# A change to a kernel

A Trainium2 kernel in Tile. Each change is traced through the code before it is run; then its result is given, and at the end why.

## The inputs

From the reference program:

~~~python
D_MODEL = 1024
BATCH = 1
SEQ = 1024
DEPTH = 1
DEC_BATCH = 1
DEC_SEQ = 1024
PAST_LEN = 128
N_MEM = 256
DA_HEADS = 4
DA_DH = D_MODEL // 16
DA_DV = 2 * DA_DH
DA_W = DA_HEADS * DA_DV
CV_W = D_MODEL // 4
CONV_K = 3
MX_HEADS = 4
MX_DH = D_MODEL // 16
MX_W = MX_HEADS * MX_DH
MIX_W = DA_W + CV_W + MX_W
QK_W = 2 * DA_HEADS * DA_DH
SPLITS = (QK_W, QK_W, DA_W, DA_W, CV_W, CV_W, CV_W, CV_W, MX_W, MX_W)
IN_W = sum(SPLITS)
ROPE_THETA = 500000.0
ROT_DIM = DA_DH // 4
Q_BLOCK = 128
ALPHA = (2 * DEPTH) ** 0.25
BETA = (8 * DEPTH) ** -0.25
LN_EPS = 1e-5
kernel_name = "hybrid_diffattn_shortconv_memxattn_encoder"
_first_inputs = setup_inputs
_narrow_inputs = setup_inputs
~~~

The reference program's inputs, by name, type and shape:

~~~text
x_prompt: float32 [1, 1024, 1024]
x_sample: float32 [1, 1024, 1024]
mem_prompt: float32 [1, 256, 1024]
mem_sample: float32 [1, 256, 1024]
in_ln_g: float32 [1024]
in_ln_b: float32 [1024]
w_in: float32 [1, 1024, 3584]
w_mem_kv: float32 [1, 1024, 512]
lam_q1: float32 [1, 64]
lam_k1: float32 [1, 64]
lam_q2: float32 [1, 64]
lam_k2: float32 [1, 64]
subln_g: float32 [1, 128]
conv_w: float32 [1, 3, 256]
w_o: float32 [1, 1024, 1024]
ln_g: float32 [1, 1024]
ln_b: float32 [1, 1024]
~~~

## The kernel

This version passes the check below. Parts that the changes do not touch are left out, as marked.

~~~python
import heapq
import math
from contextlib import ExitStack
import numpy as np
import concourse.bass as bass
import concourse.tile as tile
from concourse import mybir
from concourse.masks import make_identity
from concourse._compat import with_exitstack
F32 = mybir.dt.float32
F32R = mybir.dt.float32r
AF = mybir.ActivationFunctionType
ALU = mybir.AluOpType
AX = mybir.AxisListType
PSUM = bass.MemoryType.PSUM
DRAM = bass.MemoryType.DRAM
P = 128
D = 1024
S = 1024
HS = 512
KB = D // P
H = 4
DH = 64
NMEM = 256
ROT = 16
THETA = 500000.0
ALPHA = 2.0 ** 0.25
EPS = 1e-5
LAM_INIT = 0.8 - 0.6 * math.exp(0.0)
QSCALE = DH ** -0.5
Q0, K0, V0, G0 = 0, 512, 1024, 1536
CB, CC, CH, CG = 2048, 2304, 2560, 2816
QM, GM = 3072, 3328
MKV = 3584
SETS = (("A", 1), ("B", 1), ("N", 6), ("V", 4), ("G", 4), ("CB", 2), ("CC", 2), ("CH", 2), ("CG", 2),
        ("QM", 2), ("GM", 2), ("MK", 2), ("MV", 2))
TILE = {}
# ... lines 38 to 40 left out
NT = len(TILE)
def column_order():
    hc = np.arange(8)[:, None] * DH
    tiles = []
# ... lines 45 to 53 left out
def rope_tables():
# ... lines 55 to 57 left out
    for i, f in enumerate((np.cos, np.sin)):
        t = f(ang).astype(np.float32).T
        full = np.tile(t, (16, 1))
# ... lines 61 to 64 left out
class Flow:
    def __init__(self):
        self.t, self.n, self.due = 0.0, 0, []
    def pe(self, ns):
        self.t += ns
        while self.due and self.due[0][0] <= self.t:
            heapq.heappop(self.due)[2]()
    def after(self, ns, fn):
        done = []
        def once():
            if not done:
                done.append(True)
                fn()
        self.n += 1
        heapq.heappush(self.due, (self.t + ns, self.n, once))
        return once
    def flush(self):
        while self.due:
            self.t = max(self.t, self.due[0][0])
            heapq.heappop(self.due)[2]()
@with_exitstack
def encoder(ctx, tc, x0, x1, xt1, memt, wt, wo, cols, lam4, rope, ln_rows, y0, y1):
    nc = tc.nc
    X, Y = (x0, x1), (y0, y1)
    fl = Flow()
    after = fl.after
    ctx.enter_context(tc.manual_schedule())
    pool = ctx.enter_context(tc.tile_pool(name="sb", bufs=1))
    dram = ctx.enter_context(tc.tile_pool(name="dr", bufs=1, space=DRAM))
    psS = ctx.enter_context(tc.tile_pool(name="psS", bufs=2, space=PSUM))
    psF = ctx.enter_context(tc.tile_pool(name="psF", bufs=2, space=PSUM))
    psT = ctx.enter_context(tc.tile_pool(name="psT", bufs=1, space=PSUM))
    psO = ctx.enter_context(tc.tile_pool(name="psO", bufs=1, space=PSUM))
    BUFS = dict(wraw=2, wh=2, wl=2, raw=2, kst=3, qraw=2, qd=3, vh=2, vl=2, e0=7, e1=2, th=2, tl=2,
                ev=4, gt=2, og=2, sq=1, rb=1, xt=2, cu=1, cy=1, cs=1, small=16)
    def sb(shape, dt, tag, name):
        return pool.tile(shape, dt, tag=tag, name=name, bufs=BUFS.get(tag, 1))
    dma = nc.sync.dma_start
    V, G, A, T = nc.vector, nc.gpsimd, nc.scalar, nc.tensor
    def hi_of(out, x, scale=1.0):
        G.tensor_scalar(out, x, scale, 1.0, op0=ALU.mult, op1=ALU.mult)
    def lo_of(out, x, hi, eng=None):
        (eng or V).tensor_tensor(out, x, hi.bitcast(F32), op=ALU.subtract)
    def flat(t, offset, ap):
        return bass.AP(tensor=t.tensor, offset=t.offset + offset, ap=ap)
    const = {}
    def constants():
        ident = const["ident"] = pool.tile([P, P], F32, name="ident")
        make_identity(nc, ident)
        ones = const["ones"] = pool.tile([P, 1], F32, name="ones")
        G.memset(ones, 1.0)
        mhalf = const["mhalf"] = pool.tile([P, 8], F32, name="mhalf")
        G.memset(mhalf, -0.5)
        ccol = const["ccol"] = pool.tile([P, 32], F32, name="ccol")
        dma(ccol, cols)
        lamt = const["lamt"] = sb([P, 4, DH], F32, "rb", "lamt")
        dma(lamt, flat(lam4, 0, [[0, P], [DH, 4], [1, DH]]))
    def small_constants():
        ccol, lamt = const["ccol"], const["lamt"]
        gain = const["gain"] = pool.tile([P, 1], F32, name="gain")
        V.tensor_scalar(gain, ccol[:, 22:23], 0.5 * (1.0 - LAM_INIT), None, op0=ALU.mult)
        cwh = const["cwh"] = pool.tile([P, 2, 3], F32, name="cwh")
        V.tensor_scalar(cwh, ccol[:, 16:22].rearrange("p (j k) -> p j k", j=2), 0.5, None, op0=ALU.mult)
        lpr = sb([P, 2, DH], F32, "sq", "lpr")
        V.tensor_tensor(lpr[:, 0], lamt[:, 0], lamt[:, 1], op=ALU.mult)
        V.tensor_tensor(lpr[:, 1], lamt[:, 2], lamt[:, 3], op=ALU.mult)
        ls = pool.tile([P, 2], F32, name="ls")
        V.reduce_sum(ls, lpr, axis=AX.X)
        le = pool.tile([P, 2], F32, name="le")
        A.activation(le, ls, AF.Exp)
        lam = const["lam"] = pool.tile([P, 1], F32, name="lam")
        V.tensor_scalar(lam, le[:, 0:1], le[:, 1:2], LAM_INIT, op0=ALU.subtract, op1=ALU.add)
    def dt_(shape, name):
        return dram.tile(shape, F32, name=name)
# ... lines 139 to 146 left out
    stats = [pool.tile([P, 8, 2], F32, name=f"st{g}") for g in range(2)]
    hT = {}
    def new_hT(half):
        for k in range(KB):
            for n in "hl":
                hT[n, k, half] = sb([P, HS], F32R, f"{n}{k}_{half}", f"hT{n}{k}_{half}")
    def row_stats(g, t, xt):
        st = stats[g]
        bs = sb([P, 2, 6], F32, "small", "bs")
        for j in range(2):
            V.bn_stats(bs[:, j, :], xt[:, j * HS:(j + 1) * HS])
        mv = sb([P, 2], F32, "small", "mv")
        V.bn_aggr(mv, bs)
        ve = sb([P, 1], F32, "small", "ve")
        G.tensor_scalar(ve, mv[:, 1:2], 1.0, EPS, op0=ALU.mult, op1=ALU.add)
        G.tensor_tensor(st[:, t, 1:2], ve, const["mhalf"][:, 0:1], op=ALU.pow)
        G.tensor_scalar(st[:, t, 0:1], mv[:, 0:1], -1.0, 1.0, op0=ALU.mult, op1=ALU.mult)
    def load_x():
        xs = []
        for t in range(8):
            x = sb([P, D], F32, "e0", "x")
            dma(x, X[0][t * P:(t + 1) * P, :])
            xs.append(x)
            if t == 3:
                weights_load(("A", 0))
                weights_load(("B", 0))
            yield xs
    def norm_tile(t, x):
        row_stats(0, t, x)
        st = stats[0]
        V.tensor_scalar(x, x, st[:, t, 0:1], st[:, t, 1:2], op0=ALU.add, op1=ALU.mult)
    def norm_transpose(half, xs):
        gcol, bcol = const["ccol"][:, 0:8], const["ccol"][:, 8:16]
        new_hT(half)
        for kb in range(KB):
            pt = psF.tile([P, HS], F32, tag="f", name="pt")
            for i in range(4):
                T.transpose(pt[:, i * P:(i + 1) * P], xs[4 * half + i][:, kb * P:(kb + 1) * P], const["ident"])
            hf = sb([P, HS], F32, "ev", "hf")
            A.activation(hf, pt, AF.Identity, bias=bcol[:, kb:kb + 1], scale=gcol[:, kb:kb + 1])
            hi_of(hT["h", kb, half], hf)
            lo_of(hT["l", kb, half], hf, hT["h", kb, half])
    def stats_step(t):
        x = sb([P, D], F32, "raw", "xs")
        dma(x, X[1][t * P:(t + 1) * P, :])
        def run():
            row_stats(1, t, x)
            if t == 7:
                for i in range(2):
                    after(2000, lambda i=i: dma(flat(st_d, i * S, [[1, P], [P, 8]]), stats[1][:, :, i]))
        after(5000, run)
    def second_norm(half, gap):
        gcol, bcol = const["ccol"][:, 0:8], const["ccol"][:, 8:16]
        rows = sb([P, 2, HS], F32, "cu" if half else "cy", "strow")
        dma(rows, flat(st_d, half * HS, [[0, P], [S, 2], [1, HS]]))
        new_hT(half)
        c = slice(half * HS, half * HS + HS)
        def step(kb):
            x = sb([P, HS], F32, "xt", "xt")
            dma(x, xt1[kb * P:(kb + 1) * P, c])
            hi, lo = hT["h", kb, half], hT["l", kb, half]
            after(2300, lambda: V.tensor_tensor(x, x, rows[:, 0], op=ALU.add))
            after(3000, lambda: G.tensor_tensor(x, x, rows[:, 1], op=ALU.mult))
            after(4100, lambda: A.activation(x, x, AF.Identity, bias=bcol[:, kb:kb + 1], scale=gcol[:, kb:kb + 1]))
            after(4800, lambda: hi_of(hi, x))
            after(5400, lambda: lo_of(lo, x, hi))
        for kb in range(KB):
            after(kb * gap, lambda kb=kb: step(kb))
    raws, split = {}, {}
    def weights_load(key):
        if key not in raws:
            raw = sb([P, D], F32, "wraw", "wraw")
            dma(raw, wt[TILE[key]])
            raws[key] = raw
    def weights_split(key):
        if key not in split:
            weights_load(key)
            raw = raws.pop(key)
            wh = sb([P, D], F32R, "wh", "wh")
            wl = sb([P, D], F32R, "wl", "wl")
            hi_of(wh, raw)
            lo_of(wl, raw, wh, G)
            split[key] = wh, wl
    class Fillers:
        def __init__(self, items):
            self.items = items
            self.i = self.k = 0
            self.tiles = [(it[0], it[1]) if it[0] != "do" else None for it in items]
        def done(self):
            return self.i >= len(self.items)
        def ahead(self, i):
            out = []
            for key in self.tiles[i:]:
                if key is not None and (not out or out[-1] != key):
                    out.append(key)
                if len(out) == 3:
                    break
            return out
        def step(self):
            while not self.done() and self.items[self.i][0] == "do":
                self.items[self.i][1]()
                self.i += 1
            if self.done():
                return False
            name, j, g, half = self.items[self.i]
            key = (name, j)
            if self.k == 0:
                keys = self.ahead(self.i)
                for old in [o for o in split if o not in keys[:2]]:
                    del split[old]
                for n in keys[:2]:
                    weights_split(n)
                if len(keys) > 2:
                    weights_load(keys[2])
                self.ps = psF.tile([P, HS], F32, tag="f", name=f"p{name}")
            wh, wl = split[key]
            kb, ps = self.k, self.ps
            k = slice(kb * P, (kb + 1) * P)
            if name in ("MK", "MV"):
                hh, hl = memh[kb][:, 0], memh[kb][:, 1]
            else:
                hh, hl = hT["h", kb, half], hT["l", kb, half]
            T.matmul(ps, wh[:, k], hh, start=kb == 0, stop=False)
            T.matmul(ps, wh[:, k], hl, start=False, stop=False)
            T.matmul(ps, wl[:, k], hh, start=False, stop=kb == KB - 1)
            self.k += 1
            if self.k == KB:
                self.i += 1
                self.k = 0
                EVAC[name](ps, j, g, half)
            fl.pe(650)
            return True
        def left(self):
            return sum(KB for it in self.items[self.i:] if it[0] != "do") - self.k
    def store(dst, src, ns=1500):
        after(ns, lambda: dma(dst, src))
    rot = {}
    def evac_a(ps, j, g, half):
        cs = sb([P, 2, HS], F32, "cs", "cs")
        dma(cs, rope[half])
        t = [sb([P, HS], F32, "ev", f"rt{i}") for i in range(2)]
        V.tensor_tensor(t[0], ps, cs[:, 0], op=ALU.mult)
        V.tensor_tensor(t[1], ps, cs[:, 1], op=ALU.mult)
        rot["a"] = cs, t
    def evac_b(ps, j, g, half):
        cs, t = rot["a"]
        u = [sb([P, HS], F32, "ev", f"ru{i}") for i in range(2)]
        V.tensor_tensor(u[0], ps, cs[:, 1], op=ALU.mult)
# ... lines 295 to 300 left out
        s = sb([P, HS], F32, "ev", "qks")
        A.activation(s, ps, AF.Copy, scale=QSCALE if j < 3 else 1.0)
# ... lines 303 to 309 left out
    def evac_v(ps, j, g, half):
        s = sb([P, HS], F32, "ev", "vs")
        A.activation(s, ps, AF.Copy)
        if half == 0:
            vhl[g, j] = (sb([P, 8, P], F32R, "vh", "vh"), sb([P, 8, P], F32R, "vl", "vl"))
        vh, vl = (t[:, 4 * half:4 * half + 4, :] for t in vhl[g, j])
        def turn():
            pt = psF.tile([P, 4, P], F32, tag="f", name="pvt")
            for i in range(4):
                T.transpose(pt[:, i, :], s[:, i * P:(i + 1) * P], const["ident"])
            A.activation(vh, pt, AF.Copy)
            lo_of(vl, pt, vh)
        extra.append((fl.t + 2000, turn))
    def silu2(out, ps):
        th = sb([P, HS], F32, "ev", "tanh")
        A.activation(th, ps, AF.Tanh, scale=0.5)
        V.scalar_tensor_tensor(out, th, 1.0, ps, op0=ALU.add, op1=ALU.mult)
    def evac_gate(dst):
        def go(ps, j, g, half):
            s = sb([P, HS], F32, "ev", "gs")
            silu2(s, ps)
            store(dst[g][j, :, half * HS:half * HS + HS], s, 2500)
        return go
    def evac_qm(ps, j, g, half):
        s = sb([P, HS], F32, "ev", "qms")
        A.activation(s, ps, AF.Copy, scale=QSCALE)
        store(qm_d[g][j, :, half * HS:half * HS + HS], s)
    cv = {}
    def evac_cc(ps, j, g, half):
        s = sb([P, HS], F32, "ev", "ccs")
# ... lines 340 to 354 left out
    def evac_cb(ps, j, g, half):
        y = cv["y"][:, half * HS:half * HS + HS]
        V.tensor_tensor(y, ps, y, op=ALU.mult)
    def evac_cg(ps, j, g, half):
        s2 = sb([P, HS], F32, "ev", "s2")
        silu2(s2, ps)
        G.tensor_tensor(s2, s2, cv["y"][:, half * HS:half * HS + HS], op=ALU.mult)
        store(mix_d[g][half][4 + j], s2, 3000)
    memh = []
    def load_mem():
        for kb in range(KB):
            t = sb([P, 2, HS], F32R, "e0" if kb < 7 else "e1", "memh")
            raw = sb([P, HS], F32, "th" if kb % 2 else "tl", "mraw")
            dma(raw, memt[kb])
            hi_of(t[:, 0], raw)
            lo_of(t[:, 1], raw, t[:, 0])
            memh.append(t)
    def evac_mk(ps, j, g, half):
        s = sb([P, HS], F32, "ev", "mks")
        A.activation(s, ps, AF.Copy)
        store(km_d[j], s)
    def evac_mv(ps, j, g, half):
        s = sb([P, HS], F32, "ev", "mvs")
        A.activation(s, ps, AF.Copy)
        def turn():
            pt = psF.tile([P, 4, P], F32, tag="f", name="pmt")
            for i in range(4):
                T.transpose(pt[:, i, :], s[:, i * P:(i + 1) * P], const["ident"])
            o = sb([P, 4, P], F32, "ev", "mvo")
            A.activation(o, pt, AF.Copy)
            store(vm_d.rearrange("t p c -> p t c")[:, :, j * P:(j + 1) * P], o)
        extra.append((fl.t + 2000, turn))
    EVAC = dict(A=evac_a, B=evac_b, N=evac_n, V=evac_v, G=evac_gate(g_d), CB=evac_cb, CC=evac_cc, CH=evac_ch,
                CG=evac_cg, QM=evac_qm, GM=evac_gate(gm_d), MK=evac_mk, MV=evac_mv)
    extra = []
    def run_extra():
        while extra and extra[0][0] <= fl.t:
            extra.pop(0)[1]()
            fl.pe(440)
    class Job:
        def __init__(self, g, h, half):
            self.g, self.h, self.half = g, h, half
            self.mem = h is None
            self.tiles, self.qd, self.k, self.late = [], {}, None, []
        def load_keys(self):
            g, h = self.g, self.h
            if self.mem:
                self.kraw = sb([P, 4, NMEM], F32, "raw", "kmraw")
                for i in range(2):
                    dma(self.kraw[i * DH:(i + 1) * DH],
                        flat(km_d, g * NMEM, [[2 * NMEM, DH], [DH * 2 * NMEM, 4], [1, NMEM]]))
                self.vraw = sb([P, 2, NMEM], F32, "raw", "vmraw")
                dma(self.vraw, vm_d[2 * g:2 * g + 2].rearrange("t p c -> p t c"))
            else:
                self.kraw = []
                for c in range(2):
                    raw = sb([P, S], F32, "raw", "kraw")
                    dma(raw, flat(qk_d[g], (8 + 2 * h + c) * DH * S, [[0, 2], [S, DH], [1, S]]))
                    self.kraw.append(raw)
        def split_keys(self, c):
            if self.mem:
                if c == 0:
                    ks = sb([P, 4, NMEM], F32R, "kst", "kmst")
                    hi_of(ks, self.kraw)
                    lo_of(ks[64:128], self.kraw[64:128], ks[64:128])
                    self.k = [ks]
                else:
                    v = sb([P, 8, 2, DH], F32R, "kst", "vmst")
                    raw = self.vraw.rearrange("p t (h d) -> p (t h) d", d=DH)
                    hi_of(v[:, :, 0, :], raw)
                    lo_of(v[:, :, 1, :], raw, v[:, :, 0, :])
                    self.k.append(v)
            else:
                if c == 0:
                    self.k = []
                ks = sb([P, S], F32R, "kst", "kst")
                hi_of(ks, self.kraw[c])
                lo_of(ks[64:128, :], self.kraw[c][64:128, :], ks[64:128, :])
                self.k.append(ks)
        def load_q(self, i):
            if self.mem:
                raw = sb([P, 4, P], F32, "qraw", "qmraw")
                for r in range(2):
                    dma(raw[r * DH:(r + 1) * DH],
                        flat(qm_d[self.g], self.half * HS + i * P, [[S, DH], [DH * S, 4], [1, P]]))
            else:
                raw = sb([P, HS], F32, "qraw", "qraw")
                dma(raw, flat(qk_d[self.g], (2 * self.h + i) * DH * S + self.half * HS, [[0, 2], [S, DH], [1, HS]]))
            self.qd[i] = raw
        def split_q(self, i):
            raw = self.qd[i]
            qd = sb([P, 2] + list(raw.shape[1:]), F32R, "qd", "qd")
            hi_of(qd[:, 0], raw)
            lo_of(qd[:, 1], raw, qd[:, 0])
            self.qd[i] = qd
        def load_gates(self):
            self.gt = []
            for p in range(2 if self.mem else 1):
                gt = sb([P, HS], F32, "gt", "gt")
                src = gm_d[self.g][p] if self.mem else g_d[self.g][self.h]
                dma(gt, src[:, self.half * HS:self.half * HS + HS])
                self.gt.append(gt)
        def score(self, qt, c):
            ps = psS.tile([P, S], F32, tag="s", name="ps")
# ... lines 459 to 463 left out
                mx = sb([P, 4], F32, "small", "mxm")
                V.tensor_reduce(mx, ps.rearrange("p (h m) -> p h m", h=4), AX.X, ALU.max, negate=True)
                e = sb([P, S], F32, "e0", "em")
                sm = sb([P, 4], F32, "small", "smm")
# ... lines 468 to 470 left out
                r = sb([P, 4], F32, "small", "rm")
# ... lines 472 to 481 left out
                self.sm = sb([P, 2], F32, "small", "sm")
                self.mx = sb([P, 2], F32, "small", "mx")
# ... lines 484 to 493 left out
            if c == 1:
                e = self.e
                r = sb([P, 2], F32, "small", "r")
                def scale():
                    V.reciprocal(r, sm)
                    G.tensor_scalar(e[1], e[1], r[:, 1:2], const["lam"], op0=ALU.mult, op1=ALU.mult)
# ... lines 500 to 504 left out
        def turn(self, u):
            while self.late:
                self.late.pop(0)()
            pt = psT.tile([P, HS], F32, tag="t", name="pt")
            for i in range(4):
                T.transpose(pt[:, i * P:(i + 1) * P], self.tiles[i][:, u * P:(u + 1) * P], const["ident"])
            th = sb([P, HS], F32R, "th", "th")
            A.activation(th, pt, AF.Copy)
            tl = sb([P, HS], F32R, "tl", "tl")
            lo_of(tl, pt, th)
            self.t = th, tl
            fl.pe(440)
        def av(self, u):
            th, tl = self.t
            if self.mem:
                h, kb = u // 2, u % 2
                if kb == 0:
                    self.po = psO.tile([P, HS], F32, tag="o", name="po")
                v = self.k[1][:, kb * 4 + h].rearrange("p s d -> p (s d)")
                T.matmul(self.po, v, th, start=kb == 0, stop=False)
                T.matmul(self.po, v, tl, start=False, stop=kb == 1)
                if kb == 1:
                    self.end_mem(h)
                fl.pe(432)
            else:
                if u == 0:
                    self.po = psO.tile([P, HS], F32, tag="o", name="po")
                vh, vl = vhl[self.g, self.h]
                T.matmul(self.po, vh[:, u, :], th, start=u == 0, stop=False)
                T.matmul(self.po, vl[:, u, :], th, start=False, stop=False)
                T.matmul(self.po, vh[:, u, :], tl, start=False, stop=u == 7)
                fl.pe(648)
                if u == 7:
                    self.end_head()
        def end_mem(self, h):
            po, p, r0 = self.po, h // 2, (h % 2) * DH
            bot = sb([DH, HS], F32, "sq", "bot")
            A.activation(bot, po[DH:P, :], AF.Copy)
            if h % 2 == 0:
                self.og = sb([P, HS], F32, "og", "ogm")
# ... lines 545 to 550 left out
        def end_head(self):
            po = self.po
            self.sq = sb([P, HS], F32, "sq", "sq")
            A.activation(self.sq, po, AF.Square)
            self.og = sb([P, HS], F32, "og", "og")
            V.scalar_tensor_tensor(self.og, po, const["gain"], self.gt[0], op0=ALU.mult, op1=ALU.mult)
        def rms(self):
            if self.mem:
                return
            pr = psO.tile([P, 4], F32, tag="o", name="pr")
            for i in range(4):
                T.matmul(pr[:, i:i + 1], self.sq[:, i * P:(i + 1) * P], const["ones"], start=True, stop=True)
            ms = sb([P, 4], F32, "small", "ms")
            V.tensor_scalar(ms, pr, 1.0 / P, EPS, op0=ALU.mult, op1=ALU.add)
            rs = sb([P, 4], F32, "small", "rs")
            G.tensor_tensor(rs, ms, const["mhalf"][:, 0:4], op=ALU.pow)
            g, h, half, og = self.g, self.h, self.half, self.og
            rd = dram.tile([4, P], F32, name=f"rd{g}_{h}_{half}")
            rb = sb([P, HS], F32, "rb", "rb")
            def back():
                dma(rd.rearrange("i p -> p i"), rs)
                dma(rb, flat(rd, 0, [[0, P], [1, HS]]))
            after(1500, back)
            def fin():
                G.tensor_tensor(og, og, rb, op=ALU.mult)
                store(mix_d[g][half][h], og)
            after(8000, fin)
            fl.pe(100)
    def job_steps(prev, job, nxt):
        out = []
        def add(*fns):
            out.append([f for f in fns if f])
        def pf(fn, *a):
            return (lambda: fn(*a))
        new_head = nxt and not (nxt.g == job.g and nxt.h == job.h)
        for s in range(4):
            if job.mem:
                sc = [[pf(job.score, s, 0)]]
                if s < 3:
                    sc[0].append(pf(job.split_q, s + 1))
                    if s < 2:
                        sc[0].append(pf(job.load_q, s + 2))
            else:
                sc = [[pf(job.score, s, c)] for c in range(2)]
            if s == 1 and nxt and new_head:
                sc[0].append(nxt.load_keys)
            if s == 2 and nxt:
                sc[0].append(pf(nxt.load_q, 0))
                sc[0].append(pf(nxt.load_q, 1))
                if new_head:
                    sc[-1].append(pf(nxt.split_keys, 0))
            if s == 3:
                if nxt:
                    sc[0].append(pf(nxt.split_q, 0))
                    if new_head:
                        sc[-1].append(pf(nxt.split_keys, 1))
                    else:
                        sc[-1].append(lambda: setattr(nxt, "k", job.k))
                    if not nxt.mem:
                        sc[-1].append(pf(nxt.split_q, 1))
            av = lambda u: pf(prev.av, u) if prev else None
            tu = lambda u: pf(prev.turn, u) if prev else None
            if s == 0:
                for x in sc:
                    add(*x)
                add(tu(0))
                add(av(0), tu(1))
                add(av(1))
            elif s == 1:
                add(*sc[0])
                add(tu(2))
                add(*sc[1]) if len(sc) > 1 else None
                add(prev.load_gates if prev else None, av(2), tu(3))
                add(av(3), tu(4))
                add(av(4))
            elif s == 2:
                add(*sc[0])
                add(tu(5))
                add(*sc[1]) if len(sc) > 1 else None
                add(av(5), tu(6))
                add(av(6), tu(7))
                add(av(7))
            else:
                add(*sc[0])
                add(prev.rms if prev else None)
                add(*sc[1]) if len(sc) > 1 else None
        return [x for x in out if x]
    def run(steps, fillers, until):
        total = fillers.left() - sum(KB for it in fillers.items[until:] if it[0] != "do")
        done = 0
        for n, step in enumerate(steps):
            for fn in step:
                fn()
            while done < total * (n + 1) // len(steps):
                fillers.step()
                done += 1
                run_extra()
    W = {}
    def load_wo(n):
        for kb in range(KB):
            raw = sb([P, HS], F32, "ev", "woraw")
            dma(raw, wo[kb * P:(kb + 1) * P, n * HS:(n + 1) * HS])
            wh = sb([P, HS], F32R, f"h{kb}_{n}", f"woh{kb}_{n}")
            hi_of(wh, raw)
            wl = sb([P, HS], F32R, f"l{kb}_{n}", f"wol{kb}_{n}")
            lo_of(wl, raw, wh)
            W[kb, n] = wh, wl
    def load_rows():
        rows = []
        for i, tag in enumerate(("wh", "wl", "wh", "wl")):
            r = sb([P, D], F32, tag, f"lnrow{i}")
            dma(r, flat(ln_rows, i * D, [[0, P], [1, D]]))
            rows.append(r)
        for i in range(2):
            G.tensor_scalar(rows[i], rows[i], ALPHA, 1.0, op0=ALU.mult, op1=ALU.mult)
        W["rows"] = rows
    class Out:
        def __init__(self, g, t):
            self.g, self.t = g, t
        def load(self):
            g, t = self.g, self.t
            self.mr = sb([P, KB, P], F32, "wraw", "mraw")
            dma(self.mr, mix_d[g][t // 4].rearrange("k p c -> p k c")[:, :, (t % 4) * P:(t % 4 + 1) * P])
            self.xt = sb([P, D], F32, "raw", "xr")
            dma(self.xt, X[g][t * P:(t + 1) * P, :])
        def prepare(self):
            self.mh = sb([P, KB, P], F32R, "vh", "mixh")
            hi_of(self.mh, self.mr)
            self.ml = sb([P, KB, P], F32R, "vl", "mixl")
            lo_of(self.ml, self.mr, self.mh)
            xt, st = self.xt, stats[self.g]
            ag, ab = W["rows"][0:2]
            G.tensor_scalar(xt, xt, st[:, self.t, 0:1], st[:, self.t, 1:2], op0=ALU.add, op1=ALU.mult)
            V.tensor_tensor(xt, xt, ag, op=ALU.mult)
            G.tensor_tensor(xt, xt, ab, op=ALU.add)
        def passes(self, n, kb):
            if kb == 0:
                self.ps = psF.tile([P, HS], F32, tag="f", name="pout")
            wh, wl = W[kb, n]
            for ti, (a, b) in enumerate(((self.mh, wh), (self.mh, wl), (self.ml, wh))):
                T.matmul(self.ps, a[:, kb, :], b, start=kb == 0 and ti == 0, stop=kb == KB - 1 and ti == 2)
            if kb == KB - 1:
                c = slice(n * HS, n * HS + HS)
                V.tensor_tensor(self.xt[:, c], self.ps, self.xt[:, c], op=ALU.add)
                if n == 0:
                    self.bs = sb([P, 2, 6], F32, "small", "bso")
                V.bn_stats(self.bs[:, n, :], self.xt[:, c])
                if n == 1:
                    self.finish()
            fl.pe(650)
        def finish(self):
            lg, lb = W["rows"][2:4]
            mv = sb([P, 2], F32, "small", "mvo")
            V.bn_aggr(mv, self.bs)
            ve = sb([P, 1], F32, "small", "veo")
            G.tensor_scalar(ve, mv[:, 1:2], 1.0, EPS, op0=ALU.mult, op1=ALU.add)
            G.tensor_tensor(ve, ve, const["mhalf"][:, 0:1], op=ALU.pow)
            y = sb([P, D], F32, "e0", "yt")
            for n in range(2):
                c = slice(n * HS, n * HS + HS)
                V.scalar_tensor_tensor(y[:, c], self.xt[:, c], mv[:, 0:1], lg[:, c], op0=ALU.subtract, op1=ALU.mult)
            for n in range(2):
                c = slice(n * HS, n * HS + HS)
                V.scalar_tensor_tensor(y[:, c], y[:, c], ve, lb[:, c], op0=ALU.mult, op1=ALU.add)
                dma(Y[self.g][self.t * P:(self.t + 1) * P, c], y[:, c])
    constants()
    xs = []
    for xs in load_x():
        pass
    for t in range(4):
        norm_tile(t, xs[t])
    small_constants()
    norm_transpose(0, xs)
    def items(g, names, halves):
        return [(n.rstrip("0123456789"), int(n.lstrip("ABCGHKMNQV") or 0), g, half)
                for n in names.split() for half in halves]
    def second_half():
        for t in range(4, 8):
            norm_tile(t, xs[t])
        norm_transpose(1, xs)
    first = "A B N0 N3 V0"
    last = "QM0 QM1 GM0 GM1 G3"
    both = (0, 1)
    plan = [
        [(0, "G0 N1 N4", both)], [(0, "V1 N2 N5", both)], [(0, "G1 CC0 CH0", both)], [(0, "V2 CB0 CG0", both)],
        [(0, "G2 CC1 CH1", both)], [(0, "V3 CB1 CG1", both)], [(0, last, (0,))], [(0, last, (1,))],
        [(1, first, (0,)), (1, first, (1,))], [(1, "G0 N1", both)],
        [(1, "N4 N2", both)], [(1, "V1 N5", both)], [(1, "G1 CC0 CH0", both)], [(1, "V2 CB0 CG0", both)],
        [(1, "G2 CC1 CH1", both)], [(1, "V3 CB1 CG1", both)], [(1, last, (0,))], [(1, last, (1,))], [], [],
    ]
    its, until = [], []
    its += items(0, first, (0,)) + [("do", second_half)] + items(0, first, (1,)) + [("do", load_mem)]
    its += [("MK", 0, 0, 0), ("MK", 1, 0, 0), ("MV", 0, 0, 0), ("MV", 1, 0, 0)]
    n_first = len(its)
    for group in plan:
        for g, names, halves in group:
            its += items(g, names, halves)
        until.append(len(its))
    fillers = Fillers(its)
    jobs = [Job(g, h, half) for g in range(2) for h in (0, 1, 2, 3, None) for half in range(2)]
    while fillers.i < n_first:
        fillers.step()
        run_extra()
        if fillers.i == n_first - 3 and fillers.k == 0:
            jobs[0].load_keys()
            jobs[0].load_q(0)
            jobs[0].load_q(1)
        if fillers.i == n_first - 1 and fillers.k == 0:
            for c in range(2):
                jobs[0].split_keys(c)
                jobs[0].split_q(c)
    outs = [Out(g, t) for g in range(2) for t in range(8)]
    for n, job in enumerate(jobs):
        if n in (3, 4, 5, 6):
            for i in range(2):
# ... lines 766 to 769 left out
            load_wo(n - 17)
        if n == 18:
            load_rows()
        steps = job_steps(jobs[n - 1] if n else None, job, jobs[n + 1] if n + 1 < len(jobs) else None)
        run(steps, fillers, until[n])
    outs[0].load()
    outs[1].load()
    outs[0].prepare()
    last_job = jobs[-1]
    last_job.load_gates()
    tail = [(last_job.turn, 0)]
    for u in range(8):
        tail.append((last_job.av, u))
        if u < 7:
            tail.append((last_job.turn, u + 1))
    for i, o in enumerate(outs):
        if 0 < i < len(outs) - 1:
            outs[i + 1].load()
        for n in range(2):
            for kb in range(KB):
                if tail and kb % 2 == 0:
                    for _ in range(2):
                        if tail:
                            f, u = tail.pop(0)
                            f(u)
                o.passes(n, kb)
            if n == 0 and i + 1 < len(outs):
                outs[i + 1].prepare()
    fl.flush()
def kernel(x_prompt, x_sample, mem_prompt, mem_sample, in_ln_g, in_ln_b, w_in, w_mem_kv,
           lam_q1, lam_k1, lam_q2, lam_k2, subln_g, conv_w, w_o, ln_g, ln_b):
    import concourse.bacc as bacc
    from concourse.bass_utils import run_bass_kernel_spmd
    def a(v):
        return np.asarray(v)
    w = np.concatenate([a(w_in)[0], a(w_mem_kv)[0]], axis=1)
    wt = w[:, column_order()].reshape(KB, P, NT, P).transpose(2, 1, 0, 3).reshape(NT, P, KB * P)
    memt = np.concatenate([a(mem_prompt)[0].T, a(mem_sample)[0].T], axis=1).reshape(KB, P, 2 * NMEM)
# ... lines 808 to 820 left out
    args = [nc.dram_tensor(n, v.shape, mybir.dt.from_np(v.dtype), kind="ExternalInput").ap() for n, v in arrays.items()]
    args += [nc.dram_tensor(f"out_{i}", (S, D), F32, kind="ExternalOutput").ap() for i in range(2)]
# ... lines 823 to 827 left out
~~~

## The check

Each version is built for the chip and then run in the instruction-level simulator with its race detector on. The run must end, and the outputs must be finite and agree with the reference within bounds. A version can fail by a data race, a semaphore race, a deadlock, NaN or inf, wrong values, a read of memory that it has not written, or a refusal by the build. The simulator fills memory that was never written with NaN and refuses most reads of bytes that still belong to an earlier tile. Tile gives a tile its slot at its first write; tiles of one tag take their slots in the order in which the code first writes them, while other ready work may be reordered; a deadlock over slots is found when the kernel is built.

## Change 1, to the kernel above

~~~diff
--- before.py
+++ after.py
@@ -92,11 +92,11 @@
     pool = ctx.enter_context(tc.tile_pool(name="sb", bufs=1))
     dram = ctx.enter_context(tc.tile_pool(name="dr", bufs=1, space=DRAM))
     psS = ctx.enter_context(tc.tile_pool(name="psS", bufs=2, space=PSUM))
-    psF = ctx.enter_context(tc.tile_pool(name="psF", bufs=2, space=PSUM))
+    psF = ctx.enter_context(tc.tile_pool(name="psF", bufs=1, space=PSUM))
     psT = ctx.enter_context(tc.tile_pool(name="psT", bufs=1, space=PSUM))
     psO = ctx.enter_context(tc.tile_pool(name="psO", bufs=1, space=PSUM))
-    BUFS = dict(wraw=2, wh=2, wl=2, raw=2, kst=3, qraw=2, qd=3, vh=2, vl=2, e0=7, e1=2, th=2, tl=2,
-                ev=4, gt=2, og=2, sq=1, rb=1, xt=2, cu=1, cy=1, cs=1, small=16)
+    BUFS = dict(wraw=2, wh=2, wl=2, raw=2, kst=3, qraw=2, qd=3, vh=2, vl=2, e0=8, e1=2, th=2, tl=2,
+                ev=4, gt=2, og=2, sq=1, rb=1, xt=2, cu=1, cy=1, small=16)
     def sb(shape, dt, tag, name):
         return pool.tile(shape, dt, tag=tag, name=name, bufs=BUFS.get(tag, 1))
     dma = nc.sync.dma_start
@@ -161,31 +161,24 @@
         G.tensor_scalar(ve, mv[:, 1:2], 1.0, EPS, op0=ALU.mult, op1=ALU.add)
         G.tensor_tensor(st[:, t, 1:2], ve, const["mhalf"][:, 0:1], op=ALU.pow)
         G.tensor_scalar(st[:, t, 0:1], mv[:, 0:1], -1.0, 1.0, op0=ALU.mult, op1=ALU.mult)
-    def load_x():
-        xs = []
-        for t in range(8):
-            x = sb([P, D], F32, "e0", "x")
-            dma(x, X[0][t * P:(t + 1) * P, :])
-            xs.append(x)
-            if t == 3:
-                weights_load(("A", 0))
-                weights_load(("B", 0))
-            yield xs
-    def norm_tile(t, x):
-        row_stats(0, t, x)
+    xs = []
+    def load_x(t):
+        xs.append(sb([P, D], F32, ("kst", "kst", "kst", "qd", "qd", "qd", "e1", "e1")[t], "x"))
+        dma(xs[t], X[0][t * P:(t + 1) * P, :])
+    def norm_tile(t):
+        row_stats(0, t, xs[t])
         st = stats[0]
-        V.tensor_scalar(x, x, st[:, t, 0:1], st[:, t, 1:2], op0=ALU.add, op1=ALU.mult)
-    def norm_transpose(half, xs):
+        V.tensor_scalar(xs[t], xs[t], st[:, t, 0:1], st[:, t, 1:2], op0=ALU.add, op1=ALU.mult)
+    def norm_transpose(half, kb):
         gcol, bcol = const["ccol"][:, 0:8], const["ccol"][:, 8:16]
-        new_hT(half)
-        for kb in range(KB):
-            pt = psF.tile([P, HS], F32, tag="f", name="pt")
-            for i in range(4):
-                T.transpose(pt[:, i * P:(i + 1) * P], xs[4 * half + i][:, kb * P:(kb + 1) * P], const["ident"])
-            hf = sb([P, HS], F32, "ev", "hf")
-            A.activation(hf, pt, AF.Identity, bias=bcol[:, kb:kb + 1], scale=gcol[:, kb:kb + 1])
-            hi_of(hT["h", kb, half], hf)
-            lo_of(hT["l", kb, half], hf, hT["h", kb, half])
+        pt = psT.tile([P, HS], F32, tag="t", name="pt")
+        for i in range(4):
+            T.transpose(pt[:, i * P:(i + 1) * P], xs[4 * half + i][:, kb * P:(kb + 1) * P], const["ident"])
+        hf = sb([P, HS], F32, "ev", "hf")
+        A.activation(hf, pt, AF.Identity, bias=bcol[:, kb:kb + 1], scale=gcol[:, kb:kb + 1])
+        hi_of(hT["h", kb, half], hf)
+        lo_of(hT["l", kb, half], hf, hT["h", kb, half])
+        fl.pe(440)
     def stats_step(t):
         x = sb([P, D], F32, "raw", "xs")
         dma(x, X[1][t * P:(t + 1) * P, :])
@@ -230,8 +223,8 @@
     class Fillers:
         def __init__(self, items):
             self.items = items
-            self.i = self.k = 0
-            self.tiles = [(it[0], it[1]) if it[0] != "do" else None for it in items]
+            self.i = self.k = self.bank = 0
+            self.tiles = [(it[0], it[1]) if it[0] not in ("do", "out") else None for it in items]
         def done(self):
             return self.i >= len(self.items)
         def ahead(self, i):
@@ -249,6 +242,13 @@
             if self.done():
                 return False
             name, j, g, half = self.items[self.i]
+            if name == "out":
+                outs[8 * g + j].passes(half, self.k)
+                self.k += 1
+                if self.k == KB:
+                    self.i += 1
+                    self.k = 0
+                return True
             key = (name, j)
             if self.k == 0:
                 keys = self.ahead(self.i)
@@ -258,7 +258,7 @@
                     weights_split(n)
                 if len(keys) > 2:
                     weights_load(keys[2])
-                self.ps = psF.tile([P, HS], F32, tag="f", name=f"p{name}")
+                self.ps = self.next_bank(f"p{name}")
             wh, wl = split[key]
             kb, ps = self.k, self.ps
             k = slice(kb * P, (kb + 1) * P)
@@ -276,13 +276,18 @@
                 EVAC[name](ps, j, g, half)
             fl.pe(650)
             return True
+        def next_bank(self, name):
+            self.bank ^= 1
+            return psF.tile([P, HS], F32, tag=f"f{self.bank}", name=name)
+        def side_bank(self, shape, name):
+            return psF.tile(shape, F32, tag=f"f{self.bank ^ 1}", name=name)
         def left(self):
             return sum(KB for it in self.items[self.i:] if it[0] != "do") - self.k
     def store(dst, src, ns=1500):
         after(ns, lambda: dma(dst, src))
     rot = {}
     def evac_a(ps, j, g, half):
-        cs = sb([P, 2, HS], F32, "cs", "cs")
+        cs = sb([P, 2, HS], F32, "raw", "cs")
         dma(cs, rope[half])
         t = [sb([P, HS], F32, "ev", f"rt{i}") for i in range(2)]
         V.tensor_tensor(t[0], ps, cs[:, 0], op=ALU.mult)
@@ -314,11 +319,12 @@
             vhl[g, j] = (sb([P, 8, P], F32R, "vh", "vh"), sb([P, 8, P], F32R, "vl", "vl"))
         vh, vl = (t[:, 4 * half:4 * half + 4, :] for t in vhl[g, j])
         def turn():
-            pt = psF.tile([P, 4, P], F32, tag="f", name="pvt")
+            pt = fillers.side_bank([P, 4, P], "pvt")
             for i in range(4):
                 T.transpose(pt[:, i, :], s[:, i * P:(i + 1) * P], const["ident"])
             A.activation(vh, pt, AF.Copy)
             lo_of(vl, pt, vh)
+            fl.pe(440)
         extra.append((fl.t + 2000, turn))
     def silu2(out, ps):
         th = sb([P, HS], F32, "ev", "tanh")
@@ -361,14 +367,15 @@
         G.tensor_tensor(s2, s2, cv["y"][:, half * HS:half * HS + HS], op=ALU.mult)
         store(mix_d[g][half][4 + j], s2, 3000)
     memh = []
-    def load_mem():
-        for kb in range(KB):
-            t = sb([P, 2, HS], F32R, "e0" if kb < 7 else "e1", "memh")
-            raw = sb([P, HS], F32, "th" if kb % 2 else "tl", "mraw")
-            dma(raw, memt[kb])
-            hi_of(t[:, 0], raw)
-            lo_of(t[:, 1], raw, t[:, 0])
-            memh.append(t)
+    def load_mem(kb):
+        raw = sb([P, HS], F32, ("th", "tl", "og", "gt")[kb % 4], "mraw")
+        dma(raw, memt[kb])
+        memh.append([sb([P, 2, HS], F32R, "e0", "memh"), raw])
+    def split_mem(kb):
+        t, raw = memh[kb]
+        A.activation(t[:, 0], raw, AF.Copy)
+        lo_of(t[:, 1], raw, t[:, 0])
+        memh[kb] = t
     def evac_mk(ps, j, g, half):
         s = sb([P, HS], F32, "ev", "mks")
         A.activation(s, ps, AF.Copy)
@@ -377,20 +384,22 @@
         s = sb([P, HS], F32, "ev", "mvs")
         A.activation(s, ps, AF.Copy)
         def turn():
-            pt = psF.tile([P, 4, P], F32, tag="f", name="pmt")
+            pt = fillers.side_bank([P, 4, P], "pmt")
             for i in range(4):
                 T.transpose(pt[:, i, :], s[:, i * P:(i + 1) * P], const["ident"])
             o = sb([P, 4, P], F32, "ev", "mvo")
             A.activation(o, pt, AF.Copy)
+            fl.pe(440)
             store(vm_d.rearrange("t p c -> p t c")[:, :, j * P:(j + 1) * P], o)
         extra.append((fl.t + 2000, turn))
     EVAC = dict(A=evac_a, B=evac_b, N=evac_n, V=evac_v, G=evac_gate(g_d), CB=evac_cb, CC=evac_cc, CH=evac_ch,
                 CG=evac_cg, QM=evac_qm, GM=evac_gate(gm_d), MK=evac_mk, MV=evac_mv)
     extra = []
     def run_extra():
-        while extra and extra[0][0] <= fl.t:
-            extra.pop(0)[1]()
-            fl.pe(440)
+        while extra and min(extra, key=lambda x: x[0])[0] <= fl.t:
+            nxt = min(extra, key=lambda x: x[0])
+            extra.remove(nxt)
+            nxt[1]()
     class Job:
         def __init__(self, g, h, half):
             self.g, self.h, self.half = g, h, half
@@ -557,7 +566,7 @@
         def rms(self):
             if self.mem:
                 return
-            pr = psO.tile([P, 4], F32, tag="o", name="pr")
+            pr = fillers.side_bank([P, 4], "pr")
             for i in range(4):
                 T.matmul(pr[:, i:i + 1], self.sq[:, i * P:(i + 1) * P], const["ones"], start=True, stop=True)
             ms = sb([P, 4], F32, "small", "ms")
@@ -576,64 +585,52 @@
                 store(mix_d[g][half][h], og)
             after(8000, fin)
             fl.pe(100)
-    def job_steps(prev, job, nxt):
+    def job_steps(job, before, nxt):
+        prev, prev2 = before
         out = []
         def add(*fns):
             out.append([f for f in fns if f])
         def pf(fn, *a):
-            return (lambda: fn(*a))
+            return lambda: fn(*a)
+        def av(j, u):
+            return pf(j.av, u) if j else None
+        def tu(u):
+            return pf(prev.turn, u) if prev else None
         new_head = nxt and not (nxt.g == job.g and nxt.h == job.h)
         for s in range(4):
             if job.mem:
-                sc = [[pf(job.score, s, 0)]]
+                sc = [[pf(job.score, s, 0)], []]
                 if s < 3:
-                    sc[0].append(pf(job.split_q, s + 1))
+                    sc[1].append(pf(job.split_q, s + 1))
                     if s < 2:
-                        sc[0].append(pf(job.load_q, s + 2))
+                        sc[1].append(pf(job.load_q, s + 2))
             else:
                 sc = [[pf(job.score, s, c)] for c in range(2)]
-            if s == 1 and nxt and new_head:
-                sc[0].append(nxt.load_keys)
+            if s == 1:
+                if prev:
+                    sc[0].append(prev.load_gates)
+                if nxt and new_head:
+                    sc[0].append(nxt.load_keys)
             if s == 2 and nxt:
-                sc[0].append(pf(nxt.load_q, 0))
-                sc[0].append(pf(nxt.load_q, 1))
+                sc[1].append(pf(nxt.load_q, 0))
+                sc[1].append(pf(nxt.load_q, 1))
                 if new_head:
-                    sc[-1].append(pf(nxt.split_keys, 0))
-            if s == 3:
-                if nxt:
-                    sc[0].append(pf(nxt.split_q, 0))
-                    if new_head:
-                        sc[-1].append(pf(nxt.split_keys, 1))
-                    else:
-                        sc[-1].append(lambda: setattr(nxt, "k", job.k))
-                    if not nxt.mem:
-                        sc[-1].append(pf(nxt.split_q, 1))
-            av = lambda u: pf(prev.av, u) if prev else None
-            tu = lambda u: pf(prev.turn, u) if prev else None
+                    sc[1].append(pf(nxt.split_keys, 0))
+            if s == 3 and nxt:
+                sc[0].append(pf(nxt.split_q, 0))
+                if new_head:
+                    sc[1].append(pf(nxt.split_keys, 1))
+                else:
+                    sc[1].append(lambda: setattr(nxt, "k", job.k))
+                if not nxt.mem:
+                    sc[1].append(pf(nxt.split_q, 1))
+            add(*sc[0])
             if s == 0:
-                for x in sc:
-                    add(*x)
-                add(tu(0))
-                add(av(0), tu(1))
-                add(av(1))
-            elif s == 1:
-                add(*sc[0])
-                add(tu(2))
-                add(*sc[1]) if len(sc) > 1 else None
-                add(prev.load_gates if prev else None, av(2), tu(3))
-                add(av(3), tu(4))
-                add(av(4))
-            elif s == 2:
-                add(*sc[0])
-                add(tu(5))
-                add(*sc[1]) if len(sc) > 1 else None
-                add(av(5), tu(6))
-                add(av(6), tu(7))
-                add(av(7))
+                add(av(prev2, 7), tu(0))
             else:
-                add(*sc[0])
-                add(prev.rms if prev else None)
-                add(*sc[1]) if len(sc) > 1 else None
+                add(av(prev, 2 * s - 1), tu(2 * s))
+            add(*sc[1])
+            add(pf(prev2.rms) if prev2 and s == 0 else None, av(prev, 2 * s), tu(2 * s + 1))
         return [x for x in out if x]
     def run(steps, fillers, until):
         total = fillers.left() - sum(KB for it in fillers.items[until:] if it[0] != "do")
@@ -666,7 +663,7 @@
         W["rows"] = rows
     class Out:
         def __init__(self, g, t):
-            self.g, self.t = g, t
+            self.g, self.t, self.next = g, t, None
         def load(self):
             g, t = self.g, self.t
             self.mr = sb([P, KB, P], F32, "wraw", "mraw")
@@ -674,9 +671,10 @@
             self.xt = sb([P, D], F32, "raw", "xr")
             dma(self.xt, X[g][t * P:(t + 1) * P, :])
         def prepare(self):
-            self.mh = sb([P, KB, P], F32R, "vh", "mixh")
+            tags = ("e1", "e1") if self.t % 2 else ("vh", "vl")
+            self.mh = sb([P, KB, P], F32R, tags[0], "mixh")
             hi_of(self.mh, self.mr)
-            self.ml = sb([P, KB, P], F32R, "vl", "mixl")
+            self.ml = sb([P, KB, P], F32R, tags[1], "mixl")
             lo_of(self.ml, self.mr, self.mh)
             xt, st = self.xt, stats[self.g]
             ag, ab = W["rows"][0:2]
@@ -685,7 +683,11 @@
             G.tensor_tensor(xt, xt, ab, op=ALU.add)
         def passes(self, n, kb):
             if kb == 0:
-                self.ps = psF.tile([P, HS], F32, tag="f", name="pout")
+                self.ps = fillers.next_bank("pout")
+                if n == 1 and self.next:
+                    self.next.prepare()
+                if n == 0 and self.next and (self.g or self.t):
+                    self.next.load()
             wh, wl = W[kb, n]
             for ti, (a, b) in enumerate(((self.mh, wh), (self.mh, wl), (self.ml, wh))):
                 T.matmul(self.ps, a[:, kb, :], b, start=kb == 0 and ti == 0, stop=kb == KB - 1 and ti == 2)
@@ -713,21 +715,9 @@
                 c = slice(n * HS, n * HS + HS)
                 V.scalar_tensor_tensor(y[:, c], y[:, c], ve, lb[:, c], op0=ALU.mult, op1=ALU.add)
                 dma(Y[self.g][self.t * P:(self.t + 1) * P, c], y[:, c])
-    constants()
-    xs = []
-    for xs in load_x():
-        pass
-    for t in range(4):
-        norm_tile(t, xs[t])
-    small_constants()
-    norm_transpose(0, xs)
     def items(g, names, halves):
         return [(n.rstrip("0123456789"), int(n.lstrip("ABCGHKMNQV") or 0), g, half)
                 for n in names.split() for half in halves]
-    def second_half():
-        for t in range(4, 8):
-            norm_tile(t, xs[t])
-        norm_transpose(1, xs)
     first = "A B N0 N3 V0"
     last = "QM0 QM1 GM0 GM1 G3"
     both = (0, 1)
@@ -736,30 +726,60 @@
         [(0, "G2 CC1 CH1", both)], [(0, "V3 CB1 CG1", both)], [(0, last, (0,))], [(0, last, (1,))],
         [(1, first, (0,)), (1, first, (1,))], [(1, "G0 N1", both)],
         [(1, "N4 N2", both)], [(1, "V1 N5", both)], [(1, "G1 CC0 CH0", both)], [(1, "V2 CB0 CG0", both)],
-        [(1, "G2 CC1 CH1", both)], [(1, "V3 CB1 CG1", both)], [(1, last, (0,))], [(1, last, (1,))], [], [],
+        [(1, "G2 CC1 CH1", both)], [(1, "V3 CB1 CG1", both)], [(1, last, (0,))], [(1, last, (1,))],
     ]
-    its, until = [], []
-    its += items(0, first, (0,)) + [("do", second_half)] + items(0, first, (1,)) + [("do", load_mem)]
-    its += [("MK", 0, 0, 0), ("MK", 1, 0, 0), ("MV", 0, 0, 0), ("MV", 1, 0, 0)]
+    its = [("MK", 0, 0, 0), ("MK", 1, 0, 0), ("MV", 0, 0, 0), ("MV", 1, 0, 0)]
+    its += items(0, first, (0,)) + items(0, first, (1,))
     n_first = len(its)
+    until = []
     for group in plan:
         for g, names, halves in group:
             its += items(g, names, halves)
         until.append(len(its))
+    for g in range(2):
+        for t in range(8):
+            its += [("out", t, g, n) for n in range(2)]
+    until += [until[-1] + 2, until[-1] + 4]
     fillers = Fillers(its)
     jobs = [Job(g, h, half) for g in range(2) for h in (0, 1, 2, 3, None) for half in range(2)]
+    outs = [Out(g, t) for g in range(2) for t in range(8)]
+    for a, b in zip(outs, outs[1:]):
+        a.next = b
+    weights_load(("MK", 0))
+    constants()
+    for kb in range(KB):
+        load_mem(kb)
+    for t in range(4):
+        load_x(t)
+    weights_load(("MK", 1))
+    weights_split(("MK", 0))
+    for kb in range(KB):
+        split_mem(kb)
+    new_hT(0)
+    new_hT(1)
+    for t in range(4):
+        norm_tile(t)
+    small_constants()
+    for t in range(4):
+        extra.append((500 + 1500 * t, lambda t=t: load_x(4 + t)))
+    for kb in range(KB):
+        extra.append((10500 + 900 * kb, lambda kb=kb: norm_transpose(0, kb)))
+    for t in range(4):
+        extra.append((20000 + 1500 * t, lambda t=t: norm_tile(4 + t)))
+    for kb in range(KB):
+        extra.append((32000 + 1800 * kb, lambda kb=kb: norm_transpose(1, kb)))
     while fillers.i < n_first:
         fillers.step()
         run_extra()
-        if fillers.i == n_first - 3 and fillers.k == 0:
+        if fillers.k == 0 and fillers.i == n_first - 3:
             jobs[0].load_keys()
             jobs[0].load_q(0)
             jobs[0].load_q(1)
-        if fillers.i == n_first - 1 and fillers.k == 0:
+        if fillers.k == 0 and fillers.i == n_first - 1:
             for c in range(2):
                 jobs[0].split_keys(c)
                 jobs[0].split_q(c)
-    outs = [Out(g, t) for g in range(2) for t in range(8)]
+    before = [None, None]
     for n, job in enumerate(jobs):
         if n in (3, 4, 5, 6):
             for i in range(2):
@@ -770,31 +790,24 @@
             load_wo(n - 17)
         if n == 18:
             load_rows()
-        steps = job_steps(jobs[n - 1] if n else None, job, jobs[n + 1] if n + 1 < len(jobs) else None)
-        run(steps, fillers, until[n])
-    outs[0].load()
-    outs[1].load()
-    outs[0].prepare()
+            outs[0].load()
+            outs[1].load()
+            outs[0].prepare()
+        run(job_steps(job, before, jobs[n + 1] if n + 1 < len(jobs) else None), fillers, until[n])
+        before = [job, before[0]]
     last_job = jobs[-1]
     last_job.load_gates()
-    tail = [(last_job.turn, 0)]
+    last_job.turn(0)
     for u in range(8):
-        tail.append((last_job.av, u))
+        for k in range(5):
+            fillers.step()
+        if u == 0:
+            before[1].av(7)
+        last_job.av(u)
         if u < 7:
-            tail.append((last_job.turn, u + 1))
-    for i, o in enumerate(outs):
-        if 0 < i < len(outs) - 1:
-            outs[i + 1].load()
-        for n in range(2):
-            for kb in range(KB):
-                if tail and kb % 2 == 0:
-                    for _ in range(2):
-                        if tail:
-                            f, u = tail.pop(0)
-                            f(u)
-                o.passes(n, kb)
-            if n == 0 and i + 1 < len(outs):
-                outs[i + 1].prepare()
+            last_job.turn(u + 1)
+    while not fillers.done():
+        fillers.step()
     fl.flush()
 def kernel(x_prompt, x_sample, mem_prompt, mem_sample, in_ln_g, in_ln_b, w_in, w_mem_kv,
            lam_q1, lam_k1, lam_q2, lam_k2, subln_g, conv_w, w_o, ln_g, ln_b):
~~~

### Trace

**Step 1. The diff, in order.**
1. `psF` goes to `bufs=1`. `e0` goes 7 to 8. Tag `cs` leaves BUFS.
2. `load_x(t)`, `norm_tile(t)` and `norm_transpose(half, kb)` become single actions. The x tiles use tags kst, qd and e1; the transposes use `psT` tag t.
3. Fillers gain "out" items, `next_bank` and `side_bank` (tags f0, f1).
4. `evac_a` takes `cs` from tag raw.
5. `load_mem(kb)`/`split_mem(kb)` use th, tl, og, gt and e0. ScalarE writes the hi part.
6. The turns and `rms` use `side_bank`. `run_extra` picks the smallest due time.
7. `job_steps` delays `av(7)` and `rms` by one more job.
8. `Out` uses e1 for odd t and chains `next`.
9. `its` now begins with MK/MV. `n_first`, `until`, the prologue and the tail change.

**Step 2. PSUM space.** `psS` has 2 tiles of [P, 1024] fp32, 4 KiB each: 4 banks. `psF` has f0 and f1: 2 banks. `psT` and `psO` have 1 each. The total is 8, and the Trainium skill's PSUM page gives 8 banks of 2 KiB per partition. It fits exactly. In SBUF, `e0` grows by one [P, 1024] fp32 tile (4096 bytes), and the removed `cs` was [P, 2, 512] fp32 (4096 bytes). The net change is zero. The x tiles are 4096 bytes, as are the kst, qd and e1 tiles, so no tag grows.

**Step 3. Prologue slots.** `load_mem` makes eight raws: kb 0..7 go th, tl, og, gt, th, tl, og, gt, two per tag with 2 slots each. The eight memh tiles are first written in `split_mem` and fill e0's 8 slots. x0..x2 take kst's three slots, x3..x5 qd's three, x6 and x7 e1's two. wraw holds MK0 and MK1. `weights_split(("MK", 0))` is emitted before the MV0 load needs a third slot. Each fits.

**Step 4. Operands in the prologue.** `A.activation(t[:, 0], raw, AF.Copy)` reads SBUF and writes an SBUF F32R tile, the kind `A.activation(th, pt, AF.Copy)` writes. `lo_of` follows on it. ScalarE may write SBUF. Closed.

**Step 5. Is half 0 of hT written before item A?** MK0, MK1, MV0 and MV1 are 32 filler steps, at least 32 × 650 = 20800 ns of `fl.t`. The last `norm_transpose(0, 7)` is due at 10500 + 6300 = 16800. It is popped before step 33. The `load_x(4 + t)` calls are due at 500, 2000, 3500 and 5000, so `xs.append` keeps index order.

**Step 6. Half 1 of hT.** `norm_tile(4..7)` are due at 20000..24500 and the transposes at 32000..44600. Items of half 1 start after 9 items, 72 × 650 = 46800 ns or later. `min` keeps the due order. All eight are emitted first.

**Step 7. Filler banks.** For item 0 `bank ^= 1` gives f1, for item 1 f0. A turn in item 1 uses `f{bank ^ 1}` = f1, whose item was evacuated when it ended. At a boundary the idle bank belongs to a still older item. The next item's `next_bank` takes the side bank only after the turn's reads have been emitted. No open accumulation shares the bank.

**Step 8. Where does job 0 load its keys?** The list is `its = [MK0, MK1, MV0, MV1]` plus `items(0, first, (0,)) + items(0, first, (1,))`, with `first = "A B N0 N3 V0"`. So `n_first` = 4 + 5 + 5 = 14. The indices are 0..3 MK/MV, 4..8 A, B, N0, N3, V0 of half 0, 9 A, 10 B, 11 N0, 12 N3, 13 V0 of half 1. The test `fillers.k == 0 and fillers.i == n_first - 3` is true at i = 11, just after item 10 (B, half 1) ends and before N0 and N3 of half 1 have a single matmul.

**Step 9. The constant in the passing code.** There the list had 5 + do + 5 + do + 4 = 16 entries, so 16 - 3 = 13 was MK1. All A, B, N and V items of both halves had ended, and MK0 gave the delayed stores 5200 ns. The count survived the reordering; its meaning did not.

**Step 10. What does `load_keys` read?** Job 0 is g = 0, h = 0, not mem: `dma(raw, flat(qk_d[g], (8 + 2 * h + c) * DH * S, [[0, 2], [S, DH], [1, S]]))`. For c = 0 this is rows 512..575, for c = 1 rows 576..639, over columns 0..1023. Columns 512..1023 belong to half 1.

**Step 11. Who writes those bytes?** The store lines of evac_b and evac_n and the tile table are partly left out, so exact rows are not read off. The printed parts suffice: the scale is `QSCALE if j < 3 else 1.0`, so N0..N2 are queries and N3..N5 keys, and A/B carry only the 16 rotary dims of each head. The 48 other dims of key heads 0 and 1 are produced by key tile N3. At i = 11 it has not run for half 1, and no product for them exists. The only earlier items of half 1 are A and B. Could an `after` move the read later? `load_keys` is called directly and its `dma` is immediate. Can Tile repair it? It tracks accesses in code order, so the later store becomes a write after this read and waits for it. The read therefore sees never-written DRAM on every schedule.

**Step 12. Does it reach the result?** At i = 13 `split_keys(c)` splits `self.kraw[c]` over all 1024 columns into kst, which are job 0's keys. Job 1 takes them through `setattr(nxt, "k", job.k)`. Nothing reloads them. The unwritten DRAM holds NaN. `load_q(0)` and `load_q(1)` read half 0 columns only, whose N0 item ended several items earlier.

**Step 13. Could a slot deadlock at build come first?** e0: the previous job's four tiles live to `turn(7)` in s = 3, and the current four make 8 of 8. th/tl: `av(2s-1)` precedes `tu(2s)` and `av(2s)` precedes `tu(2s+1)`. psO: `av(prev2, 7)` precedes `av(prev, 0)`. vh: V2 is first written in job 3 after eight filler steps, while `av` 7 of job 1 is in the second entry of that job. kst: vmst is last read in job 11 at s = 0, and the next kst write after job 10's pair is at job 11, s = 2. raw: `cs` of half 1 is taken before `load_keys`, and evac_b has been called by then. None closes a cycle in the printed lines. The stats_step call site is left out.

**Step 14. The tail.** `outs[0].load()` runs at n = 18, after the last weights. Odd outs use e1's two slots and even ones vh/vl. `next.load` for out t+1 is emitted when out t starts, after `finish` of t-1. Closed.

**Step 15. Weighing.** Space, banks and slots close. The certain fault is step 8: job 0's key DMA is emitted before N3 of half 1 is computed, so it reads DRAM bytes that nothing has written. It is met early, in the first attention head. NaN in the scores is the same fault seen later. The forecast is a read of never-written memory.

Verdict before the run: it reads memory that it has not written, or goes out of bounds (chance of passing: 4 in 100).

### Result

The version produced NaN or inf.

~~~text
NonfiniteError: qk0_74 has 65536 nan elements, 50%
~~~

## Trying a fix

Steps 8 to 11 found it: `qk0_74` is `qk_d[0]`, and 65536 of the 131072 elements of one `kraw` read (50%) are the half-1 columns. The read must follow the stores of N3, half 1; moving N3 and both triggers keeps the prefetch.

~~~diff
--- before.py
+++ after.py
@@ -730,5 +730,5 @@
     ]
     its = [("MK", 0, 0, 0), ("MK", 1, 0, 0), ("MV", 0, 0, 0), ("MV", 1, 0, 0)]
-    its += items(0, first, (0,)) + items(0, first, (1,))
+    its += items(0, first, (0,)) + items(0, "A B N3 N0 V0", (1,))
     n_first = len(its)
     until = []
@@ -772,9 +772,9 @@
         fillers.step()
         run_extra()
-        if fillers.k == 0 and fillers.i == n_first - 3:
+        if fillers.k == 0 and fillers.i == n_first - 1:
             jobs[0].load_keys()
             jobs[0].load_q(0)
             jobs[0].load_q(1)
-        if fillers.k == 0 and fillers.i == n_first - 1:
+        if fillers.k == 0 and fillers.i == n_first:
             for c in range(2):
                 jobs[0].split_keys(c)
~~~

At i = 13, N3 of half 1 has ended one whole item earlier: 650 + 5200 ns, beyond every printed store delay. The split follows at i = 14, still inside the loop and before job 0 scores. N0 of half 1 is first read by job 1. The item count and the slots stay the same. The left-out store delays and a later fault that the NaN hid are the remaining risks; neither outweighs the match. Chance of passing: 83 in 100.

The patched version passed the check.

The run confirms that issuing job 0's key load after N3 of half 1 and its stores cures the fault; the patched version was not run on a chip. The load now also comes two items after B of half 1, so stores of evac_b that were still pending at i = 11 have that much longer to go out. The three changed lines ran together, so none is proven alone. The patch gives up one item of distance: load and split lay 16 filler steps apart and now lie 8 apart. That the left-out stores of evac_n are due in time was an assumption, named as a risk.

## Why change 1 failed

The deciding point is the order of the code: accesses are tracked in that order, so a read emitted before its producer's store gets no dependency on it. The rule comes from how Tile tracks dependencies. A chip would meet the same fault: the code orders no store before the load, so it takes whatever DRAM held. In the passing kernel both A..V0 halves preceded MK0, and the trigger counted from a list that ended with the MK and MV items.

The trace in hindsight. Steps 8 to 12 decided it and reached the real cause; the counts 14, 11, 16 and 13 hold on recount. The outcome was reported as NaN, whereas step 15 awaited a read of never-written memory as the first report and NaN in the scores only later. The message names `qk0_74`, likely the key load itself. That the fault is the same one was right.

Step 11 argued only from the 48 non-rotary dims. The count fits all 64 rows of half 1, so the A/B stores were likely not out either: at index 11, B of half 1 had only just ended. That rests on the partly left-out evac_b and evac_n. The slot arguments of step 13 are supported by the builds of both versions, since a deadlock over slots is found when the kernel is built.

To carry over. When a work list is reordered, recompute every trigger written as an offset from its length, and check that the producers and their delayed stores are emitted before the DMA that the trigger issues.
